# A change to a kernel

A Trainium2 kernel in Tile. Each change is traced through the code before it is run; then its result is given, and at the end why.

## The inputs

From the reference program:

~~~python
D_MODEL = 1024
BATCH = 1
SEQ = 256
DEPTH = 1
DN_HEADS = 8
DN_HEAD_DIM = 128
DN_WIDTH = DN_HEADS * DN_HEAD_DIM
DN_CONV = 5
CHUNK = 64
SC_WIDTH = D_MODEL
SC_CONV = 3
N_BRANCH = 2
IN_SIZES = (3 * DN_WIDTH, DN_WIDTH, 2 * DN_HEADS, 2 * DN_HEADS, 3 * SC_WIDTH, N_BRANCH * D_MODEL)
IN_WIDTH = sum(IN_SIZES)
N_EXPERTS = 32
TOP_K = 4
D_FF = D_MODEL
SWIGLU_LIMIT = 7.0
SWIGLU_ALPHA = 1.702
MOE_BLOCK = 256
EPS = 1e-6
kernel_name = "hybrid_gdn_shortconv_moe_adaln_encoder"
_drawn_inputs = setup_inputs
def setup_inputs(seed: int = 0) -> dict:
    key = jax.random.key(seed)
    ks = jax.random.split(key, 24)
    nrm = lambda k, shape, s: jax.random.normal(k, shape, jnp.float32) * s
    dt = jnp.exp(jax.random.uniform(ks[6], (DEPTH, 2, DN_HEADS), jnp.float32,
                                    math.log(1e-3), math.log(1e-1)))
    return {
        "x": nrm(ks[0], (BATCH, SEQ, D_MODEL), 1.0),
        "c": nrm(ks[1], (BATCH, D_MODEL), 1.0),
        "ada_w": nrm(ks[2], (DEPTH, D_MODEL, 6 * D_MODEL), 0.5 * D_MODEL ** -0.5),
        "ada_b": nrm(ks[3], (DEPTH, 6 * D_MODEL), 0.02),
        "norm1_w": 1.0 + nrm(ks[4], (DEPTH, D_MODEL), 0.02),
        "w_in": nrm(ks[5], (DEPTH, D_MODEL, IN_WIDTH), D_MODEL ** -0.5),
        "conv_qkv_w": nrm(ks[7], (DEPTH, DN_CONV, 3 * DN_WIDTH), DN_CONV ** -0.5),
        "a_log": jnp.log(jax.random.uniform(ks[8], (DEPTH, 2, DN_HEADS), jnp.float32, 1.0, 16.0)),
        "dt_bias": dt + jnp.log(-jnp.expm1(-dt)),
        "onorm_w": 1.0 + nrm(ks[9], (DEPTH, DN_HEAD_DIM), 0.02),
        "w_up_a": nrm(ks[10], (DEPTH, DN_WIDTH, D_MODEL), DN_WIDTH ** -0.5),
        "conv_sc_w": nrm(ks[11], (DEPTH, SC_CONV, SC_WIDTH), SC_CONV ** -0.5),
        "w_out_sc": nrm(ks[12], (DEPTH, SC_WIDTH, D_MODEL), SC_WIDTH ** -0.5),
        "w_o": nrm(ks[13], (DEPTH, D_MODEL, D_MODEL), D_MODEL ** -0.5),
        "norm2_w": 1.0 + nrm(ks[14], (DEPTH, D_MODEL), 0.02),
        "router_w": nrm(ks[15], (DEPTH, D_MODEL, N_EXPERTS), D_MODEL ** -0.5),
        "router_b": nrm(ks[16], (DEPTH, N_EXPERTS), 0.01),
        "moe_w1": nrm(ks[17], (DEPTH, N_EXPERTS, D_MODEL, 2 * D_FF), D_MODEL ** -0.5),
        "moe_b1": nrm(ks[18], (DEPTH, N_EXPERTS, 2 * D_FF), 0.01),
        "moe_w2": nrm(ks[19], (DEPTH, N_EXPERTS, D_FF, D_MODEL), D_FF ** -0.5),
        "moe_b2": nrm(ks[20], (DEPTH, N_EXPERTS, D_MODEL), 0.01),
        "final_norm_w": 1.0 + nrm(ks[21], (D_MODEL,), 0.02),
    }
def setup_inputs(seed=0):
    import zlib
    import numpy as np
    out = dict(_drawn_inputs(seed))
    spreads = {}
    factors = {'norm1_w': 4.619,
     'onorm_w': 63.264,
     'norm2_w': 80.808,
     'router_b': 156.96,
     'moe_b1': 200.0,
     'moe_b2': 200.0,
     'final_norm_w': 21.367}
    for name, (base, spread) in spreads.items():
        noise = np.random.default_rng([zlib.crc32(name.encode()), seed]).standard_normal(out[name].shape)
        drawn = base * np.exp(spread * noise) if base else spread * noise
        out[name] = __import__('jax').numpy.asarray(drawn.astype(out[name].dtype))
    for name, factor in factors.items():
        out[name] = (out[name] * factor).astype(out[name].dtype)
    return out
~~~

## The kernel

This version passes the check below. Parts that the changes do not touch are left out, as marked.

~~~python
from contextlib import ExitStack
from itertools import cycle, zip_longest
import concourse.bass as bass
import concourse.tile as tile
from concourse import mybir
from concourse.bass import ds
from concourse._compat import with_exitstack
from concourse.masks import make_identity
FT = mybir.dt.float32
FR = mybir.dt.float32r
BF = mybir.dt.bfloat16
I32 = mybir.dt.int32
AF = mybir.ActivationFunctionType
OP = mybir.AluOpType
PSUM = bass.MemoryType.PSUM
DRAM = bass.MemoryType.DRAM
T = 256
D = 1024
KT = D // 128
H = 8
NE = 32
# ... lines 22 to 25 left out
NQ = 8
QS = 256
GROUPS = ((2, 2, 2, 2), (3, 1, 2, 2))
FF = 1024
# ... lines 30 to 39 left out
    return bass.AP(tensor=ap.tensor, offset=ap.offset, ap=[[width, n], [1, width]])
def bcast_rows(ap, n, parts=128):
    return bass.AP(tensor=ap.tensor, offset=ap.offset, ap=[[0, parts], [1, n]])
@with_exitstack
def encoder_block(ctx, tc, x, c, ada_w, ada_b, norm1_w, w_in, conv_qkv_w, a_log, dt_bias, onorm_w,
# ... lines 45 to 47 left out
    V, A, G, PE = nc.vector, nc.scalar, nc.gpsimd, nc.tensor
# ... lines 49 to 51 left out
    consts = ctx.enter_context(tc.tile_pool(name="consts", bufs=1))
    dram = ctx.enter_context(tc.tile_pool(name="dram", bufs=1, space=DRAM))
    ident = consts.tile([128, 128], FT, name="ident")
    make_identity(nc, ident)
    ecol = consts.tile([128, 2], FT, name="ecol")
# ... lines 57 to 59 left out
    one_f = consts.tile([128, 128], FT, name="one_f")
# ... lines 61 to 69 left out
    pin = tc.keep_in_program_order
    def rsqrt(dst, src):
        n = src.shape[1]
        G.tensor_tensor(dst, src, half_m.to_broadcast([128, n]), op=OP.pow)
    xv = x[0].rearrange("(t p) d -> p t d", p=128)
    col1 = consts.tile([128, 89], FT, name="col1")
    col2 = consts.tile([128, 120], FT, name="col2")
    mod = consts.tile([128, 48], FT, name="mod")
# ... lines 78 to 83 left out
    keep = ctx.enter_context(tc.tile_pool(name="keep", bufs=1, side="right"))
    pm = ctx.enter_context(tc.tile_pool(name="pm", bufs=1, space=PSUM))
    def bank(tag, bufs, n=512):
        return pm.tile([128, n], FT, name=tag, tag=tag, bufs=bufs)
    accs = cycle(("mm", "dd", "dd", "mm", "mm", "dd"))
    def misc(n=512):
        return pm.tile([128, n], FT, name="misc", tag="pt", bufs=2)
    def acc():
        return pm.tile([128, 512], FT, name="acc", tag=next(accs), bufs=3)
    def w1_bias(pa, bsel, b1c, pss, parts=(0, 1, 2, 3), first=False, pinned=False):
        for c in parts:
            b = 32 * c
            i = PE.matmul(pss[c], bsel[b:b + 32, pa * 128:(pa + 1) * 128], b1c[b:b + 32], start=first, stop=not first,
                          tile_position=(b, 0), skip_group_check=True)
            if pinned:
                tc.keep_in_program_order(i)
# ... lines 100 to 103 left out
        return wk.tile(shape, dt, name=name, tag="hx", bufs=2)
    with ExitStack() as mix:
        late = mix.enter_context(tc.tile_pool(name="late", bufs=1))
        stream = mix.enter_context(tc.tile_pool(name="stream", bufs=1))
        early = ExitStack()
        ep = early.enter_context(tc.tile_pool(name="early", bufs=1, side="right"))
# ... lines 110 to 157 left out
        raw_pool, pinned, raw_more, raw_n = [(ep, 6)], [], [], [0]
        def load_raw(src, col, n, half=None):
# ... lines 160 to 178 left out
        def ada_mm(j):
            w = load_raw(ada_w, j * 256, 256)
            ps = bank("pt", 2)
            for k in range(KT):
                g = (k % 4) * 32
                PE.matmul(ps[g:g + 32, 0:256], crep[:, k, 0:32], w[:, k, :], start=k < 4, stop=k >= 4,
                          tile_position=(0, g), skip_group_check=True)
# ... lines 186 to 213 left out
        def split(job, behind=False):
            if job.parts:
                return
            src = job.cut(job.load())
# ... lines 218 to 251 left out
        def chunk(src, col, n=256):
# ... lines 253 to 263 left out
        def proj(src, col, act, post, lo="vv"):
            ld, box = chunk(src, col), []
            def mm(i):
                def f(wh, wl):
                    if i == 0:
                        box.append(bank("mm", 3))
                    three_pass(box[0][:, i * T:(i + 1) * T], wh, wl, *act())
                return f
# ... lines 272 to 274 left out
        def early_mm(j, parts, tiles, behind=False):
# ... lines 276 to 293 left out
        for j in range(4):
# ... lines 295 to 317 left out
            ks = slice(2 * j, 2 * j + 2)
# ... lines 319 to 326 left out
            for i in range(2):
                wh, wl = (ep.tile([128, 2, 512], FR, name=n, tag=n, bufs=4) for n in ("wh", "wl"))
                src = w[:, :, i * 512:(i + 1) * 512]
# ... lines 330 to 341 left out
        tmp = mix.enter_context(tc.tile_pool(name="dtmp", bufs=8))
# ... lines 343 to 360 left out
            def f():
                for w in what:
                    fetched[w] = fetch(*w)
# ... lines 364 to 416 left out
        dp = ctx.enter_context(tc.tile_pool(name="delta", bufs=1, side="right"))
# ... lines 418 to 469 left out
        def conv_silu(ps, tile0, dst):
            acc = t2("cacc")
            th = t2("cth2")
# ... lines 473 to 511 left out
        def delta2(hp):
            hs = slice(2 * hp, 2 * hp + 2)
            pv = pv_ps.pop(hp)
            rk = rqk[:, 1, hs]
# ... lines 516 to 567 left out
            def f():
                for b in range(b0, b1):
                    n = 31 - b
                    V.tensor_tensor(X1[:, 0:n, 0:b + 1], X2[:, b + 1:32, b:b + 1].to_broadcast([128, n, b + 1]),
                                    E[:, b:b + 1, 0:b + 1].to_broadcast([128, n, b + 1]), op=OP.mult)
                    V.tensor_tensor(E[:, b + 1:32, 0:b + 1], E[:, b + 1:32, 0:b + 1], X1[:, 0:n, 0:b + 1],
                                    op=OP.subtract)
# ... lines 575 to 591 left out
            def f():
                for g in gs:
                    py = bank("dd", 3)
                    m0 = d * 16 + g * 4
                    for j in range(4):
                        PE.matmul(py[:, j * 128:(j + 1) * 128], ed[d][:, g * 4 + j, :], LTf[:, m0 + j, :],
                                  start=True, stop=True)
                    V.tensor_tensor(LTf[:, m0:m0 + 4], py.rearrange("p (m n) -> p m n", m=4), mask_b[d], op=OP.mult)
# ... lines 600 to 670 left out
            def f():
                p = bank("dd", 3)
                for j in range(4):
                    h = 4 * g + j
                    for d in range(2):
                        PE.matmul(p[:, j * 128:(j + 1) * 128], AT[d][:, h, cc], uA[:, d, h, cc],
                                  start=d == 0, stop=d == 1)
                V.tensor_tensor(qs_[:, 4 * g:4 * g + 4, cc], p.rearrange("p (h n) -> p h n", h=4),
                                qs_[:, 4 * g:4 * g + 4, cc], op=OP.add)
                junk = tmp.tile([128, 128], FT, name="junk", tag="junk", bufs=1)
                for j in range(4):
                    h = 4 * g + j
                    A.activation(junk, qs_[:, h, cc], AF.Square, accum_out=osq[:, h, cc:cc + 1])
            return f
        def o_scale(g):
            def f():
                hs = slice(4 * g, 4 * g + 4)
                V.tensor_scalar(fq[:, hs], rqk[:, 0, hs], 128.0 ** -0.5, None, op0=OP.mult)
                V.tensor_tensor(osq[:, hs], osq[:, hs], fq[:, hs], op=OP.mult)
                V.tensor_tensor(osq[:, hs], osq[:, hs], fq[:, hs], op=OP.mult)
                V.tensor_scalar(osq[:, hs], osq[:, hs], 1.0 / 128, EPS, op0=OP.mult, op1=OP.add)
                rsqrt(fl(orr[:, hs]), fl(osq[:, hs]))
                V.tensor_tensor(orr[:, hs], orr[:, hs], fq[:, hs], op=OP.mult)
                for h in range(4 * g, 4 * g + 4):
                    for cc in range(2):
                        if ("aa", "aa")[g][cc] == "a":
                            A.activation(qs_[:, h, cc], qs_[:, h, cc], AF.Copy, scale=orr[:, h, cc:cc + 1])
                        else:
                            V.tensor_scalar(qs_[:, h, cc], qs_[:, h, cc], orr[:, h, cc:cc + 1], None, op0=OP.mult)
# ... lines 700 to 706 left out
            def f():
                sz = fetch("siz_d", hp)
                p = bank("dd", 3)
                for i, cc, o in four:
                    PE.transpose(p[:, o:o + 128], qs_[:, 2 * hp + i, cc], ident)
                ot = t2("ot")
                hs = slice(2 * hp, 2 * hp + 2)
                V.scalar_tensor_tensor(ot, pair(p), onw, sz, op0=OP.mult, op1=OP.mult)
                A.copy(oh_box[0][:, hs], ot)
                V.tensor_tensor(oh_box[1][:, hs], ot, oh_box[0][:, hs].bitcast(FT), op=OP.subtract)
            return f
        yb_box, sb2_box, gbs = [], [], {}
        def yb_alloc():
            raw_more.clear()
            yb_box.append(late.tile([128, KT, T], FR, name="ybh", tag="a8c"))
            yb_box.append(late.tile([128, KT, T], FR, name="ybl", tag="a8d"))
# ... lines 723 to 728 left out
        def ui_jobs(i):
            def post(ps):
                cg = cgs[i]
                V.tensor_tensor(cg, pair(ps), cg, op=OP.mult)
                acc = t2("sacc")
# ... lines 734 to 742 left out
        def bg_jobs(i):
            def post(ps):
                acc = cgs.pop(i)
# ... lines 746 to 774 left out
        def ada_half(lot, q, kh):
# ... lines 776 to 778 left out
            c0 = 2048 + (4 * lot + q) * 512
# ... lines 780 to 812 left out
        def router_load():
            rbox.append(stream.tile([128, KT, 36], FT, name="rw", tag="crep")[:, :, 0:NE])
            rbox.append(consts.tile([128, NE], FT, name="rb"))
            rbox.append(consts.tile([128, 2, 4], FT, name="ssp"))
# ... lines 817 to 819 left out
        def w_half():
# ... lines 821 to 824 left out
            if i == NHALF - 2:
                pair_box.append(wp_box[0].tile([128, 2, 2, 2, 512], FT, name="wst", tag="pair", bufs=1))
# ... lines 827 to 829 left out
        def w1_tile(p, k, m, regs):
            w = w_half()
            src = (moe_w1[0, 2 * p + m:2 * p + m + 1] if p < 2 else moe_w1[0, ds(regs[2 * (p % 2) + m], 1)])
# ... lines 833 to 860 left out
        def load_x1():
            s_box.append(late.tile([128, KT, T], FR, name="sh", tag="a8c"))
            s_box.append(late.tile([128, KT, T], FR, name="sl", tag="a8d"))
            x1_box.append(keep.tile([128, 2, D], FT, name="x1", tag="x1"))
# ... lines 865 to 868 left out
        def route_t(i, ts=(0, 1)):
            def f():
                x1 = x1_box[0]
                if ts[0] == 0:
                    xTs.append(tmp.tile([128, 2, 2, 128], FT, name="xT", tag="t4"))
                xT, n = xTs[i], len(ts)
                p = bank("dd", 3)[:, 0:n * 256].rearrange("p (t k n) -> p t k n", t=n, k=2)
                for j, t in enumerate(ts):
                    for kk in range(2):
                        m = PE.transpose(p[:, j, kk], x1[:, t, (2 * i + kk) * 128:(2 * i + kk + 1) * 128], ident)
                        if n == 1:
                            pin(m)
                if n == 2:
                    A.copy(xT, p)
                else:
                    (V.tensor_copy if "av"[ts[0]] == "v" else A.copy)(xT[:, ts[0]], p[:, 0])
            return f
        def route_m(i, ts=(0, 1)):
            def f():
                if i == 0:
                    pl_box.extend([bank("pt", 2), bank("pt", 2)])
                for t in ts:
                    for kk in range(2):
                        k = 2 * i + kk
                        m = PE.matmul(pl_box[t][:, 0:NE], xTs[i][:, t, kk], rbox[0][:, k],
                                      start=k == 0, stop=k == KT - 1)
                        if i == 3:
                            pin(m)
            return f
# ... lines 898 to 906 left out
        def wo_jobs(i):
            ld, box = chunk(w_o, i * 256), []
            def mm(kh):
                def f(wh, wl):
                    if kh == 0:
                        box.extend([bank("mm", 3), bank("mm", 3)])
                    sh, sl = s_box
                    for t in range(2):
                        o = box[t][:, 0:256]
                        tk = slice(t * 128, (t + 1) * 128)
                        for k4 in range(4):
                            k = 4 * kh + k4
                            PE.matmul(o, sh[:, k, tk], wh[:, k4], start=k == 0, stop=False)
                            PE.matmul(o, sh[:, k, tk], wl[:, k4], start=False, stop=False)
                            PE.matmul(o, sl[:, k, tk], wh[:, k4], start=False, stop=k == KT - 1)
                return f
            def post():
                cs = slice(i * 256, (i + 1) * 256)
                x1 = x1_box[0]
                dx = t2("dx")
                for t in range(2):
                    V.tensor_tensor(dx[:, t], box[t][:, 0:256], gtm_box[0][:, cs], op=OP.mult)
                    V.tensor_tensor(x1[:, t, cs], x1[:, t, cs], dx[:, t], op=OP.add)
                for t in range(2):
                    A.activation(dx[:, t], x1[:, t, cs], AF.Square, accum_out=rbox[2][:, t, i:i + 1])
            return [Job(ld, lambda w, kh=kh: w[:, 4 * kh:4 * kh + 4, :], mm(kh), post if kh else None)
# ... lines 933 to 935 left out
        def nada(n=1):
            return [op for _, op in zip(range(n), ada)]
# ... lines 938 to 947 left out
        nx = lambda it, n: [j for _, j in zip(range(n), it)]
# ... lines 949 to 957 left out
        for i, st in enumerate(steps):
# ... lines 959 to 967 left out
        em.add(list(ada), [o_sum(g, cc) for g in range(2) for cc in range(2)], lambda: prefetch(2), sb2_alloc, router_load, mod_rows)
# ... lines 969 to 973 left out
        for i in range(4):
            if i < 3:
                late_items.append(ahead(*[("sb_d", i + 1)] * (gbe > i + 1), ("siz_d", i + 1)))
            else:
                late_items.append(ahead(("ta_d", 0), ("ta_d", 1)))
# ... lines 979 to 982 left out
        for i in range(3):
            late_items += [wos[i + 1][0], route_t(i), wos[i + 1][1]] + [route_m(i)] * (i < 2)
# ... lines 985 to 991 left out
        for i, it in enumerate(tail):
# ... lines 993 to 997 left out
        def sum_squares():
            V.tensor_reduce(ss2, rbox[2][:, :, 0:3], axis=mybir.AxisListType.X, op=OP.add)
            V.tensor_scalar(ss2, ss2, 1.0 / D, EPS, op0=OP.mult, op1=OP.add)
        ss2 = consts.tile([128, 2], FT, name="ss2")
        def bias_load():
            b1c = dp.tile([128, 512], FT, name="b1c", tag="m2")
            for b in range(4):
                pin(nc.sync.dma_start(b1c[32 * b:32 * b + 32], moe_b1[0][:, 512 * b:512 * b + 512]))
            bsel = tri_ul
            off = 0
            for m, g in enumerate(GROUPS[0]):
                V.tensor_scalar(bsel[:, off:off + 32 * g], ecol[:, 0:1].to_broadcast([128, 32 * g]), float(m), None,
                                op0=OP.is_equal)
                off += 32 * g
            rbox.extend([b1c, bsel])
        pss0, bias_parts = [], []
        def bias0(n, pinned=True):
            if not pss0:
                pss0.extend(acc() for _ in range(4))
# ... lines 1017 to 1025 stand in the diff
        ssp, cbr = rbox[2], rbox[1]
        pin(V.scalar_tensor_tensor(ss2, ssp[:, :, 3], 1.0 / D, ss2, op0=OP.mult, op1=OP.add))
        rs2 = consts.tile([128, 2], FT, name="rs2")
        rsqrt(rs2, ss2)
        lg = consts.tile([128, 2, NE + 4], FT, name="lg")
        V.memset(lg[:, :, NE:NE + 4], -3.0e38)
        for t in range(2):
            pin(V.scalar_tensor_tensor(lg[:, t, 0:NE], pl_box[t][:, 0:NE], rs2[:, t:t + 1], cbr,
                                       op0=OP.mult, op1=OP.add))
    x1 = x1_box[0]
    tap("x1", x1)
    work = ctx.enter_context(tc.tile_pool(name="work", bufs=1))
    moe = ctx.enter_context(tc.tile_pool(name="moe", bufs=1))
    h2h = moe.tile([128, 2, D], FR, name="h2h")
    h2l = moe.tile([128, 2, D], FR, name="h2l")
    def norm_cols(cs):
        for t in range(2):
            A.activation(h2h[:, t, cs], x1[:, t, cs], AF.Copy, scale=rs2[:, t:t + 1])
        for t in range(2):
            pin(V.scalar_tensor_tensor(h2l[:, t, cs], x1[:, t, cs], rs2[:, t:t + 1], h2h[:, t, cs].bitcast(FT),
# ... lines 1046 to 1054 left out
    G.affine_select(out=tri_s, in_=one_f, pattern=[[1, 128]], compare_op=OP.is_gt, fill=0.0,
                    base=0, channel_multiplier=-1)
    tgt = moe.tile([128, NQ, 4], FT, name="tgt")
    G.iota(tgt[:, 0], pattern=[[1, 4]], base=-4, **io)
    for m, (st, b0) in enumerate(((1, 0), (-1, 27), (-1, 13), (1, 14))):
        G.iota(tgt[:, 1:, m], pattern=[[st, NQ - 1]], base=b0, **io)
    erow = moe.tile([128, NE], FT, name="erow")
    G.iota(erow, pattern=[[1, NE]], base=0, **io)
# ... lines 1063 to 1069 stand in the diff
    pidx_i = moe.tile([1, NE], I32, name="pidx_i")
    nov = moe.tile([1, NE + 1], I32, name="nov")
    sel4 = moe.tile([128, 2, 4, NE], FT, name="sel4")
    mr = moe.tile([128, 2, NE + 4], FT, name="mr")
# ... lines 1074 to 1076 left out
    gat = moe.tile([128, 2, 4, NE], FT, name="gat")
    rk = moe.tile([128, 2, NE], FT, name="rk")
    cnt = moe.tile([128, 1], FT, name="cnt")
    key = moe.tile([128, 3], FT, name="key")
    keyr = moe.tile([128, NE], FT, name="keyr")
    def members(q):
        off = 0
        for m, g in enumerate(GROUPS[min(q, 1)]):
            yield 4 * q + m, off, 32 * g
            off += 32 * g
    def bias_rows(q):
        bsel = work.tile([128, QS], FT, name="bsel", tag="bsel", bufs=1)
        for cpos, off, n in members(q):
            V.tensor_copy(bsel[:, off:off + n], perm[:, cpos:cpos + 1].to_broadcast([128, n]))
        return bsel
    prk = misc()
    mx = [moe.tile([128, 8], FT, name=f"mx{t}") for t in range(2)]
    for t in range(2):
        pin(V.max(mx[t], lg[:, t]))
    for t in range(2):
        pin(V.memset(mx[t][:, TOPK:8], -3.0e38))
        pin(V.match_replace(out=mr[:, t], in_to_replace=mx[t], in_values=lg[:, t], imm_value=-3.3e38))
    sel = sel4[:, :, 0]
    pin(V.tensor_tensor(sel, mr[:, :, 0:NE], lg[:, :, 0:NE], op=OP.not_equal))
    tap("lg", lg)
# ... lines 1102 to 1108 stand in the diff
    def spare(tag, cols=512):
        return work.tile([128, cols], FT, name="wst", tag=tag, bufs=2 if tag in ("g", "ysb", "aT") else 1)
    e4 = dp.tile([128, 1024], FT, name="wst", tag="e4")
    for k, m, ts in ((KT - 2, 0, [fw, spare("pg"), spare("pgT")]), (KT - 2, 1, [spare("aT", 1024), spare("aT", 1024)]),
                     (KT - 1, 0, [spare("g"), spare("g"), spare("u"), spare("th")]),
                     (KT - 1, 1, [spare("ysb"), spare("ysb"), e4])):
        c, qs = 0, []
        for t in ts:
            n = t.shape[1]
            nc.sync.dma_start(t, moe_w1[0, m, k * 128:(k + 1) * 128, c:c + n])
# ... lines 1119 to 1126 stand in the diff
            for t in range(2):
                pin(V.tensor_tensor(P[:, t].rearrange("p (m s) -> p m s", m=4),
                                    iota[:, None, 0:64].to_broadcast([128, 4, 64]),
                                    rk[:, t, 0:4, None].to_broadcast([128, 4, 64]), op=OP.is_equal))
            return P
        for t in range(2):
            for cpos, off, n in members(q):
                V.tensor_scalar(P[:, t, off:off + n], iota[:, 0:n], rks[:, 0, t, cpos:cpos + 1], None, op0=OP.is_equal)
        return P
    def gather_part(P, xq, ks):
        p = misc()
        for kk, k in enumerate(ks):
            o = p[:, kk * QS:(kk + 1) * QS]
# ... lines 1140 to 1165 stand in the diff
            for cpos, off, n in members(q):
                V.tensor_scalar(pg[:, t, off:off + n], iota[:, 0:n], rks[:, 0, t, cpos:cpos + 1],
                                rks[:, 1, t, cpos:cpos + 1], op0=OP.is_equal, op1=OP.mult)
# ... lines 1169 to 1175 stand in the diff
    def owners(q):
        return [m for m, g in enumerate(GROUPS[min(q, 1)]) for _ in range(g)]
    def swiglu(n, g_ps, u_ps):
        g = work.tile([128, 512], FT, name="g", tag="g", bufs=2)
        u = work.tile([128, 512], FT, name="u", tag="u", bufs=1)
        th = work.tile([128, 512], FT, name="th", tag="th", bufs=1)
        V.tensor_scalar(g[:n], g_ps[:n], 7.0, None, op0=OP.min)
        A.activation(th[:n], g[:n], AF.Tanh, scale=0.851)
        V.tensor_scalar(u[:n], u_ps[:n], 7.0, -7.0, op0=OP.min, op1=OP.max)
        V.scalar_tensor_tensor(g[:n], u[:n], 1.0, g[:n], op0=OP.add, op1=OP.mult)
        V.scalar_tensor_tensor(g[:n], th[:n], 1.0, g[:n], op0=OP.add, op1=OP.mult)
        return g
# ... lines 1188 to 1226 stand in the diff
        return moe_w2[0, 2 * p + m:2 * p + m + 1] if p < 2 else moe_w2[0, ds(regs[2 * (p % 2) + m], 1)]
    def scaled(ps, c0, n):
        y = work.tile([128, 512], FT, name="ysb", tag="ysb", bufs=2)[:, 0:n]
        V.tensor_tensor(y, ps[:, 0:n], gtf_box[0][:, c0:c0 + n], op=OP.mult)
        return y
    def w2_pair(p, aT, gt, regs, mids={}):
        q, pa = divmod(p, 2)
        own = owners(q)[4 * pa:4 * pa + 4]
        ys = [acc() for _ in range(2)]
        for c in range(4):
            w = []
            for m in range(2):
                t = w_half()
                nc.sync.dma_start(t, w2_rows(p, m, regs)[:, 256 * c:256 * c + 256].rearrange("e (p i) n -> p (e i n)", i=2))
                w.append(t.rearrange("p (i n) -> p i n", i=2))
            for i in range(2):
# ... lines 1243 to 1257 stand in the diff
        c0, n = parts[0][0], sum(n for _, n in parts)
        ys = [acc() for _ in parts]
        nc_ = 2048 // (2 * n)
        for c1 in range(0, 4, nc_):
            w = []
            for m in range(2):
                t = w_half()[:, 0:nc_ * 2 * n].rearrange("p (c i n) -> p c i n", c=nc_, i=2)
                src = w2_rows(p, m, regs)
                for c in range(nc_):
                    nc.sync.dma_start(t[:, c], src[:, 256 * (c1 + c):256 * (c1 + c) + 256, c0:c0 + n]
                                      .rearrange("e (p i) n -> p (e i) n", i=2))
                w.append(t)
            for c in range(nc_):
                for i in range(2):
# ... lines 1272 to 1295 stand in the diff
        V.scalar_tensor_tensor(key[:, 0:1], cnt, 32.0, ecol[:, 0:1], op0=OP.mult, op1=OP.subtract)
        V.scalar_tensor_tensor(keyr, p[:, 0:NE], 32.0, erow, op0=OP.mult, op1=OP.subtract)
        V.tensor_scalar(keyr, keyr, key[:, 0:1], None, op0=OP.is_gt)
        V.tensor_reduce(key[:, 1:2], keyr[:, 4:NE], axis=mybir.AxisListType.X, op=OP.add)
        V.tensor_tensor(key[:, 1:2], key[:, 1:2], ecol[:, 1:2], op=OP.mult)
        V.tensor_scalar(key[:, 2:3], ecol[:, 0:1], 4.0, 0.0, op0=OP.subtract, op1=OP.min)
        V.tensor_tensor(key[:, 1:2], key[:, 1:2], key[:, 2:3], op=OP.add)
        V.tensor_scalar(perm, tgt.rearrange("p q m -> p (q m)"), key[:, 1:2], None, op0=OP.is_equal)
# ... lines 1304 to 1306 left out
            V.scalar_tensor_tensor(ex[:, t], ex[:, t], 1.0, sel[:, t], op0=OP.mult, op1=OP.mult,
                                   accum_out=den[:, t:t + 1])
        V.reciprocal(den, den)
        for t in range(2):
# ... lines 1311 to 1330 stand in the diff
        no = work.tile([128, NE, 8], FT, name="no", tag="u", bufs=1)[0:1]
        V.tensor_tensor(no, ex1[:, :, None].to_broadcast([1, NE, 8]), j32[:, None, :].to_broadcast([1, NE, 8]), op=OP.is_gt)
        nof = moe.tile([1, NE + 1], FT, name="nof")
# ... lines 1334 to 1361 stand in the diff
        c0, n = PARTS[i]
        xv = x1[:, t, c0:c0 + n]
        o = ssf[:, t, i:i + 1]
        junk = work.tile([128, 512], FT, name="junk", tag="th" if eng == "a" else "u", bufs=1)[:, 0:n]
        if eng == "a":
            A.activation(junk, xv, AF.Square, accum_out=o)
        else:
            V.scalar_tensor_tensor(junk, xv, 1.0, xv, op0=OP.mult, op1=OP.mult, accum_out=o)
    def finish_part(xf, i, engs="aa"):
        cs = slice(PARTS[i][0], PARTS[i][0] + PARTS[i][1])
        for t in range(2):
# ... lines 1373 to 1430 stand in the diff
        with tc.For_i(0, NE, 1) as cp:
            pq, gq, ohe = ov[:, 0:2], ov[:, 2:4], ov[:, 4:5]
            V.tensor_copy(pq, rks[:, 0, :, ds(cp, 1)].rearrange("p t e -> p (t e)"))
            V.tensor_copy(gq, rks[:, 1, :, ds(cp, 1)].rearrange("p t e -> p (t e)"))
            V.tensor_copy(ohe, perm[:, ds(cp, 1)])
            e = nc.values_load(pidx_i[0:1, ds(cp, 1)], min_val=0, max_val=NE - 1)
            nb = nc.values_load(nov[0:1, ds(cp, 1)], min_val=0, max_val=8)
            with tc.For_i(0, nb, 1) as b:
# ... lines 1439 to 1445 left out
                p = misc()
                for k in range(KT):
                    n = 0
                    for t in range(2):
                        for hx in (h2h, h2l):
                            PE.matmul(p[:, k * 32:(k + 1) * 32], hx[:, t, k * 128:(k + 1) * 128].bitcast(FT),
                                      Po[:, t], start=n == 0, stop=n == 3, skip_group_check=True)
                            n += 1
                    A.activation(xo[:, k], p[:, k * 32:(k + 1) * 32], AF.Identity, scale=afc[:, k:k + 1],
                                 bias=mod[:, 24 + k:25 + k])
                gto = ov[0:32, 512:768].rearrange("p (t n) -> p t n", t=2)
                p = misc()
                for t in range(2):
                    PE.transpose(p[0:32, t * 128:(t + 1) * 128], Pg[:, t], ident)
                A.copy(gto, p[0:32, 0:T].rearrange("p (t n) -> p t n", t=2))
                aTo = ov[:, 768:1024].rearrange("p (k n) -> p k n", n=32)
                for half in range(2):
                    pss = [acc() for _ in range(2)]
                    for gu in range(2):
                        bs = slice(32 * (2 * gu + half), 32 * (2 * gu + half) + 32)
                        PE.matmul(pss[gu][0:32], ohe[bs].to_broadcast([NE, 32]), b1c[bs],
                                  start=True, stop=False, tile_position=(bs.start, 0), skip_group_check=True)
                    for k in range(KT):
                        wo = wp_box[0].tile([128, 2, 2, 512], FT, name="wst", tag="wst")[:, 0]
                        for gu in range(2):
                            c0 = gu * FF + half * 512
                            nc.sync.dma_start(wo[:, gu], moe_w1[0, ds(e, 1), k * 128:(k + 1) * 128, c0:c0 + 512]
                                              .rearrange("e p n -> p (e n)"))
                        for gu in range(2):
                            PE.matmul(pss[gu][0:32], xo[:, k], wo[:, gu], start=False, stop=k == KT - 1,
                                      skip_group_check=True)
                    act_t(32, swiglu(32, *pss), aTo[:, half * 4:half * 4 + 4, :])
                for half in range(2):
                    y = acc()
                    for f in range(KT):
                        wo = wp_box[0].tile([128, 2, 2, 512], FT, name="wst", tag="wst")[:, 0]
                        nc.sync.dma_start(wo[:, 0], moe_w2[0, ds(e, 1), f * 128:(f + 1) * 128,
                                                           half * 512:(half + 1) * 512]
                                          .rearrange("e p n -> p (e n)"))
                        PE.matmul(y[0:32], aTo[:, f], wo[:, 0], start=f == 0, stop=f == KT - 1,
                                  skip_group_check=True)
                    yo = work.tile([128, 512], FT, name="ysb", tag="ysb", bufs=2)[0:32]
                    V.tensor_tensor(yo, y[0:32], gtf_box[0][0:32, half * 512:(half + 1) * 512], op=OP.mult)
                    combine([gto], [yo], half * 512, 512)
        for i in range(len(PARTS) - 1):
            finish_part(xf, i)
    finish_part(xf, len(PARTS) - 1, "av")
    ss3 = moe.tile([128, 2], FT, name="ss3")
    rs3 = moe.tile([128, 2], FT, name="rs3")
    V.tensor_reduce(ss3, ssf, axis=mybir.AxisListType.X, op=OP.add)
    V.tensor_scalar(ss3, ss3, 1.0 / D, EPS, op0=OP.mult, op1=OP.add)
# ... lines 1497 to 1503 left out
_INS = ['x', 'c', 'ada_w', 'ada_b', 'norm1_w', 'w_in', 'conv_qkv_w', 'a_log', 'dt_bias', 'onorm_w', 'w_up_a',
        'conv_sc_w', 'w_out_sc', 'w_o', 'norm2_w', 'router_w', 'router_b', 'moe_w1', 'moe_b1', 'moe_w2',
        'moe_b2', 'final_norm_w']
_OUTS = [((1, 256, 1024), 'float32')]
def kernel(**inputs):
# ... lines 1509 to 1515 left out
    for name in _INS:
        a = _np.ascontiguousarray(inputs[name])
        arrays[f"in_{name}_dram"] = a
        args.append(nc.dram_tensor(f"in_{name}_dram", a.shape, _mybir.dt.from_np(a.dtype), kind="ExternalInput").ap())
    for i, (shape, dtype) in enumerate(_OUTS):
        dt = _mybir.dt.from_np(_np.dtype(dtype))
        args.append(nc.dram_tensor(f"out_{i}_dram", shape, dt, kind="ExternalOutput").ap())
# ... lines 1523 to 1527 left out
~~~

## The check

Each version is built for the chip and then run in the instruction-level simulator with its race detector on. The run must end, and the outputs must be finite and agree with the reference within bounds. A version can fail by a data race, a semaphore race, a deadlock, NaN or inf, wrong values, a read of memory that it has not written, or a refusal by the build. The simulator fills memory that was never written with NaN and refuses most reads of bytes that still belong to an earlier tile. Tile gives a tile its slot at its first write; tiles of one tag take their slots in the order in which the code first writes them, while other ready work may be reordered; a deadlock over slots is found when the kernel is built.

## Change 1, to the kernel above

~~~diff
--- before.py
+++ after.py
@@ -1017,9 +1017,14 @@
                 bias_parts.extend(range(4))
             w1_bias(0, rbox[4], rbox[3], pss0, bias_parts[:n], True, pinned)
             del bias_parts[:n]
-        nbs = (0, 1, 2, 1)
-        last = [route_t(3, (0,)), lambda: bias0(nbs[0]), route_m(2), sum_squares, route_t(3, (1,)), lambda: bias0(nbs[1], True),
-                route_m(3, (0,)), route_m(3, (1,)), lambda: bias0(nbs[2])]
+        busy_box = []
+        def busy(n):
+            if not busy_box:
+                busy_box.append(bank("mm", 3))
+            for _ in range(n):
+                pin(PE.matmul(busy_box[0][:, 0:128], ident, one_f, start=True, stop=True, skip_group_check=True))
+        last = [route_t(3, (0,)), route_m(2), sum_squares, route_t(3, (1,)), lambda: busy(3),
+                route_m(3, (0,)), route_m(3, (1,)), lambda: bias0(4), lambda: busy(3)]
         em.add(lambda: prefetch(100), *last)
         em.run()
         tap("oh", oh_box[0].bitcast(FT))
@@ -1063,7 +1068,6 @@
     j32 = moe.tile([1, 8], FT, name="j32")
     G.iota(j32, pattern=[[32, 8]], base=0, **io)
     b1c, bsel0 = rbox[3:5]
-    b2c = work.tile([128, 256], FT, name="b2c", tag="bsel", bufs=1)
     fw = moe.tile([128, D], FT, name="fw")
     rks = moe.tile([128, 2, 2, NE], FT, name="rks")
     perm = moe.tile([128, NE], FT, name="perm")
@@ -1102,7 +1106,7 @@
     pin(PE.matmul(prk[:, 0:NE], tri_s, sel[:, 0], start=True, stop=True, skip_group_check=True))
     pin(PE.matmul(prk[:, NE:2 * NE], one_f, sel[:, 0], start=True, stop=False, skip_group_check=True))
     pin(PE.matmul(prk[:, NE:2 * NE], tri_s, sel[:, 1], start=False, stop=True, skip_group_check=True))
-    bias0(1)
+    busy(4)
     norm_cols(slice(0, 256))
     pin(V.scalar_tensor_tensor(rk, prk[:, 0:2 * NE].rearrange("p (t e) -> p t e", t=2), 1.0, sel,
                                op0=OP.add, op1=OP.mult))
@@ -1119,8 +1123,11 @@
             qs += [t[:, o:o + 512] for o in range(0, n, 512)]
             c += n
         pre.setdefault((0, k), []).append(qs)
-    for b in range(4):
-        nc.sync.dma_start(b2c[32 * b:32 * b + 32], moe_b2[0][:, 256 * b:256 * b + 256])
+    held = [pin]
+    def mm(*a, **kw):
+        return held[0](PE.matmul(*a, **kw))
+    def tr(*a, **kw):
+        return held[0](PE.transpose(*a, **kw))
     def slots_of(q):
         P = work.tile([128, 2, QS], FR, name="P", tag="P", bufs=1)
         if q == 0:
@@ -1140,26 +1147,15 @@
             n = 0
             for t in range(2):
                 for hx in (h2h, h2l):
-                    i = PE.matmul(o, hx[:, t, k * 128:(k + 1) * 128], P[:, t],
+                    mm(o, hx[:, t, k * 128:(k + 1) * 128], P[:, t],
                                   start=n == 0, stop=n == 3, skip_group_check=True)
                     n += 1
-                    if len(ks) == 1:
-                        pin(i)
             if k % 2:
                 V.tensor_scalar(xq[:, k], o, afc[:, k:k + 1], mod[:, 24 + k:25 + k], op0=OP.mult, op1=OP.add)
             else:
                 A.activation(xq[:, k], o, AF.Identity, scale=afc[:, k:k + 1], bias=mod[:, 24 + k:25 + k])
     def xq_tile():
         return work.tile([128, KT, QS], FT, name="XT", tag="XT", bufs=1)
-    def gather(P, mids={}):
-        xq = xq_tile()
-        for k2 in range(KT // 2):
-            if k2 in mids:
-                mids[k2]()
-            gather_part(P, xq, (2 * k2, 2 * k2 + 1))
-        if KT // 2 in mids:
-            mids[KT // 2]()
-        return xq
     def gates_of(q):
         pg = work.tile([128, 2, QS], FT, name="pg", tag="pg", bufs=1)
         for t in range(2):
@@ -1169,7 +1165,7 @@
         p = misc()
         for pa in range(2):
             for t in range(2):
-                PE.transpose(p[:, (pa * 2 + t) * 128:(pa * 2 + t + 1) * 128], pg[:, t, pa * 128:(pa + 1) * 128], ident)
+                tr(p[:, (pa * 2 + t) * 128:(pa * 2 + t + 1) * 128], pg[:, t, pa * 128:(pa + 1) * 128], ident)
         gt = work.tile([128, 2, 2, 128], FT, name="pgT", tag="pgT", bufs=1)
         A.copy(gt, p.rearrange("p (a t n) -> p a t n", a=2, t=2))
         return gt
@@ -1188,39 +1184,39 @@
     def act_t(n, g, dst):
         p = misc()
         for f in range(4):
-            PE.transpose(p[:, f * 128:f * 128 + n], g[:n, f * 128:(f + 1) * 128], ident[:n, :n])
+            tr(p[:, f * 128:f * 128 + n], g[:n, f * 128:(f + 1) * 128], ident[:n, :n])
         A.activation(dst, p.rearrange("p (f n) -> p f n", f=4)[:, :, :n], AF.Copy, scale=0.5)
-    def w1_pair(p, xq, bsel, pss, regs, mid):
+    def w1_pair(p, xq, bsel, pss, regs, mids):
         q, pa = divmod(p, 2)
         own = owners(q)[4 * pa:4 * pa + 4]
         if p:
-            w1_bias(pa, bsel, b1c, pss, first=True)
+            w1_bias(pa, bsel, b1c, pss, first=True, pinned=True)
         for k in range(KT):
             w = w1_load(p, k, regs)
             for c in range(4):
                 for j in range(4):
-                    pin(PE.matmul(pss[c][j * 32:(j + 1) * 32], xq[:, k, (4 * pa + j) * 32:(4 * pa + j + 1) * 32],
+                    mm(pss[c][j * 32:(j + 1) * 32], xq[:, k, (4 * pa + j) * 32:(4 * pa + j + 1) * 32],
                                   w[own[j] % 2][c], start=False, stop=k == KT - 1,
-                                  tile_position=(0, 32 * j), skip_group_check=True))
+                                  tile_position=(0, 32 * j), skip_group_check=True)
             if p == 0 and k < KT - 2:
                 gather_part(P0, xq, (k + 2,))
-            if k == 3:
-                mid()
+            for f in mids.get(k, ()):
+                f()
         return [swiglu(128, pss[half], pss[2 + half]) for half in range(2)]
-    def to_ff(gs, hold=lambda i: i):
+    def to_ff(gs):
         aT = work.tile([128, KT, 128], FT, name="aT", tag="aT", bufs=2)
         for half in range(2):
             ps = misc()
             for i in range(4):
                 c0 = 256 * (i // 2) + i % 2
-                hold(PE.transpose(ps[:, i * 128:(i + 1) * 128], gs[half][:, c0:c0 + 255:2], ident))
+                tr(ps[:, i * 128:(i + 1) * 128], gs[half][:, c0:c0 + 255:2], ident)
             A.activation(aT[:, 4 * half:4 * half + 4], ps.rearrange("p (f n) -> p f n", f=4), AF.Copy, scale=0.5)
         return aT
-    def combine(gt, ysb, c0, n, hold=lambda i: i):
+    def combine(gt, ysb, c0, n):
         for t in range(2):
             p = misc()
             for pa in range(len(ysb)):
-                hold(PE.matmul(p[:, 0:n], gt[pa][:, t], ysb[pa], start=pa == 0, stop=pa == len(ysb) - 1))
+                mm(p[:, 0:n], gt[pa][:, t], ysb[pa], start=pa == 0, stop=pa == len(ysb) - 1)
             xv = x1[:, t, c0:c0 + n]
             V.tensor_tensor(xv, xv, p[:, 0:n], op=OP.add)
     def w2_rows(p, m, regs):
@@ -1243,15 +1239,12 @@
                 f = 2 * c + i
                 for h in range(2):
                     for j in range(4):
-                        pin(PE.matmul(ys[h][j * 32:(j + 1) * 32], aT[:, f, j * 32:(j + 1) * 32],
+                        mm(ys[h][j * 32:(j + 1) * 32], aT[:, f, j * 32:(j + 1) * 32],
                                       w[own[j] % 2][:, i, 512 * h:512 * h + 512], start=f == 0, stop=f == KT - 1,
-                                      tile_position=(0, 32 * j), skip_group_check=True))
-            if c in mids:
-                mids[c]()
-        def finish(hold=lambda i: i):
-            for h in range(2):
-                combine([gt[:, pa]], [scaled(ys[h], 512 * h, 512)], 512 * h, 512, hold)
-        return finish
+                                      tile_position=(0, 32 * j), skip_group_check=True)
+            for f in mids.get(c, ()):
+                f()
+        return [lambda h=h, y=scaled(ys[h], 512 * h, 512): combine([gt[:, pa]], [y], 512 * h, 512) for h in range(2)]
     def w2_cols(p, parts, aT, gt, regs, mids={}):
         q, pa = divmod(p, 2)
         own = owners(q)[4 * pa:4 * pa + 4]
@@ -1272,24 +1265,22 @@
                     f = 2 * (c1 + c) + i
                     for y, (o, no) in zip(ys, parts):
                         for j in range(4):
-                            pin(PE.matmul(y[j * 32:(j + 1) * 32, 0:no], aT[:, f, j * 32:(j + 1) * 32],
+                            mm(y[j * 32:(j + 1) * 32, 0:no], aT[:, f, j * 32:(j + 1) * 32],
                                           w[own[j] % 2][:, c, i, o - c0:o - c0 + no], start=f == 0, stop=f == KT - 1,
-                                          tile_position=(0, 32 * j), skip_group_check=True))
-                if c1 + c in mids:
-                    mids[c1 + c]()
+                                          tile_position=(0, 32 * j), skip_group_check=True)
+                for f in mids.get(c1 + c, ()):
+                    f()
         for y, (o, no) in zip(ys, parts):
-            combine([gt[:, pa]], [scaled(y, o, no)], o, no, pin)
+            combine([gt[:, pa]], [scaled(y, o, no)], o, no)
     gtf_box = []
-    def route_rest():
-        gtf = dp.tile([128, D], FT, name="gtf", tag="e4")
-        gtf_box.append(gtf)
+    def route_counts():
         for t in range(2):
             V.tensor_copy(sel4[:, t, 1:4], sel4[:, t, 0:1].to_broadcast([128, 3, NE]))
         p = misc()
-        PE.matmul(p[:, 0:NE], one_f, sel4[:, 0, 1], start=True, stop=False, skip_group_check=True)
-        PE.matmul(p[:, 0:NE], one_f, sel4[:, 1, 1], start=False, stop=True, skip_group_check=True)
-        for t in range(2):
-            PE.matmul(p[:, NE:NE + 1], sel4[:, t].rearrange("p b e -> p (b e)"), one_f[:, 0:1],
+        mm(p[:, 0:NE], one_f, sel4[:, 0, 1], start=True, stop=False, skip_group_check=True)
+        mm(p[:, 0:NE], one_f, sel4[:, 1, 1], start=False, stop=True, skip_group_check=True)
+        for t in range(2):
+            mm(p[:, NE:NE + 1], sel4[:, t].rearrange("p b e -> p (b e)"), one_f[:, 0:1],
                       start=t == 0, stop=t == 1, skip_group_check=True)
         V.tensor_copy(cnt, p[:, NE:NE + 1])
         V.tensor_scalar(ecol[:, 1:2], ecol[:, 0:1], 4.0, None, op0=OP.is_ge)
@@ -1311,20 +1302,22 @@
             V.tensor_scalar(gat[:, t], ex[:, t, None, :].to_broadcast([128, 4, NE]), den[:, t:t + 1], None, op0=OP.mult)
         p = misc()
         for t in range(2):
-            PE.transpose(p[0:NE, t * 128:(t + 1) * 128], rk[:, t], ident)
-            PE.transpose(p[:, (2 + t) * 128:(3 + t) * 128], gat[:, t].rearrange("p b e -> p (b e)"), ident)
+            tr(p[0:NE, t * 128:(t + 1) * 128], rk[:, t], ident)
+            tr(p[:, (2 + t) * 128:(3 + t) * 128], gat[:, t].rearrange("p b e -> p (b e)"), ident)
         rT = work.tile([NE, 2, 128], FT, name="rT", tag="ysb", bufs=2)
         A.copy(rT, p[0:NE, 0:256].rearrange("p (t n) -> p t n", t=2))
         gT = work.tile([128, 2, 128], FT, name="gT", tag="ysb", bufs=2)
         A.copy(gT, p[:, 256:512].rearrange("p (t n) -> p t n", t=2))
+        return rT, gT
+    def route_order(rT, gT):
         p = misc()
         for i, src in enumerate((rT, gT)):
             for t in range(2):
-                PE.matmul(p[:, (2 * i + t) * NE:(2 * i + t + 1) * NE], src[0:NE, t], perm[0:NE], start=True, stop=True)
+                mm(p[:, (2 * i + t) * NE:(2 * i + t + 1) * NE], src[0:NE, t], perm[0:NE], start=True, stop=True)
         V.tensor_copy(rks, p[:, 0:4 * NE].rearrange("p (i t e) -> p i t e", i=2, t=2))
         p = misc()
-        PE.matmul(p[0:1, 0:NE], ecol[0:NE, 0:1], perm[0:NE], start=True, stop=True)
-        PE.matmul(p[0:1, NE:2 * NE], cnt[0:NE], perm[0:NE], start=True, stop=True)
+        mm(p[0:1, 0:NE], ecol[0:NE, 0:1], perm[0:NE], start=True, stop=True)
+        mm(p[0:1, NE:2 * NE], cnt[0:NE], perm[0:NE], start=True, stop=True)
         V.tensor_copy(pidx_i, p[0:1, 0:NE])
         ex1 = moe.tile([1, NE], FT, name="ex1")
         V.tensor_tensor(ex1, p[0:1, NE:2 * NE], capr[0:1], op=OP.subtract)
@@ -1334,28 +1327,44 @@
         V.tensor_reduce(nof[:, 0:NE], no, axis=mybir.AxisListType.X, op=OP.add)
         V.tensor_reduce(nof[:, NE:NE + 1], nof[:, 0:NE], axis=mybir.AxisListType.X, op=OP.add)
         V.tensor_copy(nov, nof)
-        for h in range(2):
+    def gate_rows(h):
+            if h == 0:
+                gtf_box.append(dp.tile([128, D], FT, name="gtf", tag="e4"))
+            gtf = gtf_box[0]
             p = misc()
             for k in range(4):
-                PE.matmul(p[:, 128 * k:128 * k + 128], mod[:, 40 + 4 * h + k:41 + 4 * h + k].to_broadcast([128, 128]), ident,
+                mm(p[:, 128 * k:128 * k + 128], mod[:, 40 + 4 * h + k:41 + 4 * h + k].to_broadcast([128, 128]), ident,
                           start=True, stop=True, skip_group_check=True)
             A.copy(gtf[:, 512 * h:512 * h + 512], p)
+    def second_bias():
+        both = work.tile([128, 512], FT, name="b2", tag="th", bufs=1)
+        b2c, gT = both[:, 0:256], both[:, 256:512].rearrange("p (t n) -> p t n", t=2)
+        for b in range(4):
+            nc.scalar.dma_start(b2c[32 * b:32 * b + 32], moe_b2[0][:, 256 * b:256 * b + 256])
+        p = misc()
+        for t in range(2):
+            tr(p[:, t * 128:(t + 1) * 128], gat[:, t].rearrange("p b e -> p (b e)"), ident)
+        A.copy(gT, p[:, 0:256].rearrange("p (t n) -> p t n", t=2))
         for b in range(4):
             bs = slice(32 * b, 32 * b + 32)
-            V.tensor_tensor(b2c[bs], b2c[bs], gtf[bs, 256 * b:256 * b + 256], op=OP.mult)
-        for t in range(2):
-            for b in range(4):
-                p = misc()
-                PE.matmul(p[:, 0:256], gT[32 * b:32 * b + 32, t], b2c[32 * b:32 * b + 32], start=True, stop=True,
-                          tile_position=(32 * b, 0), skip_group_check=True)
-                xv = x1[:, t, b * 256:(b + 1) * 256]
-                V.tensor_tensor(xv, xv, p[:, 0:256], op=OP.add)
+            V.tensor_tensor(b2c[bs], b2c[bs], gtf_box[0][bs, 256 * b:256 * b + 256], op=OP.mult)
+        def rows(t, bs):
+            def f():
+                for b in bs:
+                    p = misc()
+                    mm(p[:, 0:256], gT[32 * b:32 * b + 32, t], b2c[32 * b:32 * b + 32], start=True, stop=True,
+                       tile_position=(32 * b, 0), skip_group_check=True)
+                    xv = x1[:, t, b * 256:(b + 1) * 256]
+                    V.tensor_tensor(xv, xv, p[:, 0:256], op=OP.add)
+            return f
+        return [rows(t, bs) for t in range(2) for bs in ((0, 1), (2, 3))]
     P0 = slots_of(0)
     xq = xq_tile()
     for k2 in range(1, 4):
         norm_cols(slice(256 * k2, 256 * k2 + 256))
     for k in range(2):
         gather_part(P0, xq, (k,))
+    busy(2)
     PARTS = ((0, 512), (512, 256), (768, 256))
     ssf = moe.tile([128, 2, len(PARTS)], FT, name="ssf")
     def square(t, i, eng="a"):
@@ -1373,58 +1382,77 @@
             square(t, i, engs[t])
         for t in range(2):
             V.tensor_tensor(xf[:, t, cs], x1[:, t, cs], fw[:, cs], op=OP.mult)
-    def final_row():
-        for h, tag in enumerate(("pg", "P")):
-            row = work.tile([128, 512], FT, name="row", tag=tag, bufs=1)[0:1]
-            nc.sync.dma_start(row, bass.AP(tensor=final_norm_w.tensor, offset=final_norm_w.offset + 512 * h,
-                                           ap=[[D, 1], [1, 512]]))
-            p = misc()
-            PE.matmul(p, one_f[0:1], row, start=True, stop=True)
-            A.copy(fw[:, 512 * h:512 * h + 512], p)
-    aTs, gts, regs, gs, bsel = {}, {}, [None] * NQ, {}, bsel0
+    def final_row(h):
+        row = work.tile([128, 512], FT, name="row", tag="u", bufs=1)[0:1]
+        nc.scalar.dma_start(row, bass.AP(tensor=final_norm_w.tensor, offset=final_norm_w.offset + 512 * h,
+                                       ap=[[D, 1], [1, 512]]))
+        p = misc()
+        mm(p, one_f[0:1], row, start=True, stop=True)
+        A.copy(fw[:, 512 * h:512 * h + 512], p)
+    aTs, gts, regs, gs, bsel, sums = {}, {}, [None] * NQ, {}, bsel0, {}
     NP = 2 * NQ
-    def first_product(p):
-        nonlocal xq, bsel
+    Ps, turned = {}, []
+    def first_product(p, mids):
         q, pa = divmod(p, 2)
-        nxt = []
         if pa == 0 and q:
             _, regs[q] = nc.values_load_multi_w_load_instructions(
                 pidx_i[0:1, 4 * q:4 * q + 4], engines=[mybir.EngineType.SP], min_val=0, max_val=NE - 1)
-        def mid():
-            if p == 2:
-                final_row()
-            if pa == 1:
-                gts[q] = gates_of(q)
-                if q + 1 < NQ:
-                    nxt.append(slots_of(q + 1))
-        gs[p] = w1_pair(p, xq, bsel, [acc() for _ in range(4)] if p else pss0, regs[q], mid)
+        gs[p] = w1_pair(p, xq, bsel, pss0 if p == 0 else [acc() for _ in range(4)], regs[q], mids)
+    def turn(p):
+        aTs[p] = to_ff(gs.pop(p))
+    def gates(q):
+        gts[q] = gates_of(q)
+    def slots(q):
+        Ps[q] = slots_of(q)
+    def second_product(p, mids):
+        sums[p] = w2_pair(p, aTs.pop(p), gts[p // 2], regs[p // 2], mids)
+    for p in range(NP):
+        q, pa = divmod(p, 2)
+        at = {k: [] for k in range(KT)}
+        for i, f in enumerate(sums.pop(p - 2, ())):
+            at[i].append(f)
+        if p == 1:
+            at[1].append(lambda: route_order(*turned))
+            at[6].append(lambda: turn(0))
+        if p == 2:
+            at[4].append(lambda: final_row(0))
+            at[5].append(lambda: final_row(1))
+        if p == 3:
+            at[2].append(lambda: turned.extend(second_bias()))
+            for i in range(4):
+                at[4 + i].append(lambda i=i: turned[2 + i]())
+        if pa:
+            at[4 - (p == 3)].append(lambda: gates(q))
+            if q + 1 < NQ:
+                at[3].append(lambda: slots(q + 1))
+        first_product(p, at)
         if p == 0:
-            route_rest()
-        if nxt:
-            xq = gather(nxt.pop())
-            bsel = bias_rows(q + 1)
-    def second_product(p, mids={}):
-        return w2_pair(p, aTs.pop(p), gts[p // 2], regs[p // 2], mids)
-    for p in range(NP - 1):
-        first_product(p)
+            turned.extend(route_counts())
         if p == 4:
             n_over = nc.values_load(nov[0:1, NE:NE + 1], min_val=0, max_val=8 * NE)
             pin(V.memset(warm, 0.0))
             pin(A.activation(warm, warm, AF.Tanh))
             pin(G.memset(half_m, -0.5))
         if p:
-            second_product(p - 1)()
-        aTs[p] = to_ff(gs.pop(p))
-    first_product(NP - 1)
-    def turn():
-        aTs[NP - 1] = to_ff(gs.pop(NP - 1), pin)
-    finish = second_product(NP - 2, {1: turn})
+            at = {c: [] for c in range(4)}
+            if p == 1:
+                for h in range(2):
+                    at[h].append(lambda h=h: gate_rows(h))
+            if pa and q + 1 < NQ:
+                xq = xq_tile()
+                for c in range(4):
+                    at[c].append(lambda c=c: gather_part(Ps[q + 1], xq, (2 * c, 2 * c + 1)))
+            at[1 if p == NP - 1 else 2].append(lambda: turn(p))
+            second_product(p - 1, at)
+            if pa and q + 1 < NQ:
+                bsel = bias_rows(q + 1)
     xf = work.tile([128, KT, QS], FT, name="XT", tag="XT", bufs=1).rearrange("p (t a) b -> p t (a b)", t=2)
-    last = (NP - 1, aTs[NP - 1], gts[NQ - 1], regs[NQ - 1])
-    w2_cols(last[0], PARTS[0:2], *last[1:], {0: lambda: finish(pin)})
+    last = (aTs[NP - 1], gts[NQ - 1], regs[NQ - 1])
+    w2_cols(NP - 1, PARTS[0:2], *last, {i: [f] for i, f in enumerate(sums.pop(NP - 2))})
     for i in range(2):
         finish_part(xf, i)
-    w2_cols(last[0], PARTS[2:3], *last[1:])
+    w2_cols(NP - 1, PARTS[2:3], *last)
+    held[0] = lambda i: i
     with tc.If(n_over > 0):
         ov = work.tile([128, KT, 128], FT, name="over", tag="aT", bufs=2).rearrange("p b n -> p (b n)")
         V.tensor_tensor(rks[:, 0], rks[:, 0], capr[:, None, :].to_broadcast([128, 2, NE]), op=OP.subtract)
~~~

### Trace

1. The hunks, in order.
- 1017: the four bias matmuls become one `bias0(4)`; new `busy(n)` writes one `bank("mm", 3)` tile, `busy_box[0]`.
- 1063: `b2c` leaves tag `bsel`.
- 1102: `bias0(1)` becomes `busy(4)`.
- 1119: the `moe_b2` load goes; `mm`, `tr` pin the TensorE instructions issued through them, through `held[0]`.
- 1140 to 1272: `gather` is removed; `mids` become lists; `w1_bias` is pinned; `w2_pair` calls `scaled` at once (tag `ysb`, 2 slots) and returns deferred `combine` calls (tag `pt`, 2 banks).
- 1272 to 1334: `route_rest` splits into `route_counts`, `route_order`, `gate_rows` (tag `e4`), `second_bias` (tag `th`, 1 slot); `busy(2)` after the first gathers.
- 1373: `final_row(h)` on tag `u`; the loop over p is rescheduled (tags `P`, `XT`, `bsel`, `pg`, `pgT`, `aT`, `g`); pinning ends before `tc.If`.

2. Can the `busy` tile have an `mm` bank? PSUM holds `mm` 3, `dd` 3, `pt` 2, all 8 banks. `accs = cycle(("mm", "dd", "dd", "mm", "mm", "dd"))`. The printed `acc()` calls start with `pss0`: mm, dd, dd, mm. `busy_box[0]` is first written in `busy(3)`, before `bias0(4)`, and last written in `busy(2)`, before `w1_pair(0)`. So `mm` holds busy, `pss0[0]`, `pss0[3]`: 3 of 3. The `wo_jobs` pair `bank("mm", 3)` is read by `post`, and `route_t(3)` reads the `x1` columns that `post` writes, so those banks are released before `busy(3)`. The next `mm` request is p=1, after `busy(2)`. It fits with no bank to spare.

3. Bias coverage: `bias_parts` is [0,1,2,3], `bias_parts[:4]` takes all four with `start=first` True, each into its own bank; `w1_pair(0)` continues with `start=False`. `busy` writes only its own bank, [128,128] fp32 from SBUF `ident` and `one_f`, and nobody reads it.

4. Accumulator rotation. p=1 `pss`: mm, dd, mm, dd; `ys(0)`: dd, mm; p=2 `pss`: mm, dd, mm, dd; `ys(1)`: dd, mm; p=3: mm, dd, mm, dd. At `w1_bias(1)`: `mm` needs two of three; one was busy's, the second comes from `pss0[0]` after `swiglu(128, pss[0], pss[2])`. `swiglu(0)` needs `g`, `u`, `th`, held by `spare` weights for k=7, freed by the k=7 matmuls earlier on TensorE. `ys` banks are released by `scaled`, written in the same call, which step 6 follows.

5. Tag `g` (2 slots), `aT` (2 slots). `gs[0]` holds both `g` slots until `turn(0)` at p=1, k=6; `swiglu(1)` follows k=7. `turn(p)` sits at c=2 of `second_product(p-1)`, before `swiglu(p+1)`. `aT`: `aTs[0]` written p=1 k=6 (spares freed at p=0 k=6), read through `w2_pair(0)`; `aTs[1]` takes the second slot at c=2; `aTs[2]` at c=2 of `w2_pair(1)` reuses the slot of `aTs[0]`, finished. Two slots suffice; for p=15 the turn at c=1 reuses that of `aTs[13]`.

6. Tag `ysb` (2 slots), in order of first write: two spares (read p=0 k=7), `rT`, `gT` (`route_counts`, after `w1_pair(0)`), read last in `route_order` at p=1 k=1. The second `gT` lives in `both`, tag `th`, so the first is not held to p=3. Then y0, y1 of `w2_pair(0)`, read by `combine` at p=2 k=0 and k=1; y0, y1 of `w2_pair(1)` come after `first_product(2)`. At the end, `sums[14]` is consumed at c=0 and c=1 of `w2_cols`, where n = 768, `nc_` = 2048 // 1536 = 1, c1 = 0..3, so both keys fire before its two `scaled` calls. `sums[13]` is popped at p=15. In the `mids` loop `f` is rebound, and `f = 2 * c + i` resets it each trip. Each new pair finds both slots read.

7. Single-slot tags.
- `th`: `swiglu(2)`'s tile, then `both` (p=3 k=2), last read by `turned[5]` at k=7, emitted inside the loop before `swiglu(3)`. `turned` is [rT, gT] at `route_order(*turned)`, later six entries; indices 2..5 are the four `rows`.
- `u`: `no` (p=1 k=1), `swiglu(1)`, `row` h=0 (p=2 k=4), `row` h=1 (k=5), `swiglu(2)`; each is read before the next is written.
- `P`: `P0` last read at p=0 k=5; `Ps[q+1]` written at k=3 of p=2q+1, read in that p's `second_product`.
- `XT`: the new `xq` is first written at c=0 of `second_product`, after `w1_pair(p)` ended k=7; the lambdas run within the same iteration and see it. c=0..3 write k=0..7.
- `pgT`: `gts[q]` is written at k=4 (k=3 for p=3) of p=2q+1. The old `gts[q-1]` is last read by the `combine` of `sums[2q-1]`, at k=0, 1 of the same p. Earlier, so no cycle.
- `bsel`: written after `second_product`, old tile read at `w1_bias(p)`.
- `e4`: spare read at p=0 k=7; `gtf` written at c=0, 1 of `w2_pair(0)`, before `scaled` reads it.

8. Who writes before the moved reads? `rks`, `pidx_i`, `nov`: `route_order`, p=1 k=1; read by `slots(1)` k=3, `gates(0)` k=4, `regs[1]` at p=2, `n_over` at p=4. `perm`, `gat`: `route_counts`. `fw`: spare weights until p=0 k=6, rewritten at p=2, read in `finish_part`. `b2c`: four DMAs cover 128 partitions, columns 0:256; `gT` columns 256:512 by `A.copy`. `pre` weights for p=1 do not need registers (`p < 2`).

9. Legality. `nc.scalar.dma_start` is a plain fp32 copy on a hardware-descriptor queue. `V.tensor_tensor(b2c[bs], b2c[bs], gtf_box[0][bs, ...])` starts both inputs at partition 32b. The `rows` matmul has `tile_position=(32 * b, 0)` matching its operands, each into its own `misc()` tile, so two row tiles never share a bank at the same time.

10. Tag `pt` under pinning: every `misc()` tile is written by TensorE and drained by VectorE or ScalarE right after in the code. `prk` holds one bank until `rk`, `pl_box` is drained by `lg`. In `gather_part` with two ks, ScalarE reads columns 0:256 while TensorE writes 256:512 of one bank; Tile serialises such pairs within a tile. Could a drain be stuck behind a waiting instruction on its queue? The ScalarE DMA for `row` waits on the `u` slot, released by `swiglu(1)` on VectorE, which precedes it; `row` h=1 waits on the h=0 matmul, pinned earlier. With all TensorE work in code order and every release above preceding its request, no cycle forms.

11. The weight slots: most of the body of `w_half` and the body of `w1_load` (within lines 821 to 860) are left out. Loads for p≥2 wait on `regs`, now ready at p=1 k=1; weights of `w2_pair(0)` are requested after that. The number of `w_half` calls is unchanged; their order at the tail has `w2_pair(14)` after `first_product(15)` as before.

12. Values: all additions to `x1` (bias rows at p=3, combines) come after `norm_cols`, and before `finish_part`; `scaled` columns match `combine` columns 512h. `sums[0..14]` are each consumed once, p=15 through `w2_cols`.

13. Weighing. No printed line gives a fault. The remaining risk is a slot deadlock from the full pinning with unprinted allocations. The riskiest new access is `gtf` and the deferred `ysb` tiles, closed by `at[h].append(lambda h=h: gate_rows(h))` and `at[i].append(f)` at k=0, 1; the tightest count is `mm`, closed by the last `busy(2)` standing before p=1. The version is expected to pass.

Verdict before the run: it passes the check (chance of passing: 66 in 100).

### Result

The version passed the check.

## Why change 1 passed

A near version failed with a data race:

~~~text
PsumBankConflict: PSUM bank conflict (core 0): PE WRITE(misc_6014) and the earlier PE WRITE(misc_6014) both use PSUM bank 6, partitions 0-31, and nothing orders them: the earlier instruction is PE instruction #3634 and engine PE is only synchronized with PE instructions through #3597. PSUM collision: two Tensor Engine matmuls from different row tiles (stationary operands at SBUF partitions 0 and 32, tiling mode 32x128) write the same PSUM bank quadrant (partitions 0-127 and 0-127) without ordering. The PE array runs different row tiles of one tiling mode concurrently; on trn2 this is NRT error 1004 (PSUM_COLLISION) at 4 or more fp32 columns per matmul and silently wrong sums at 1-2 columns.
[cut]
~~~

From that version to this one:

~~~diff
--- before.py
+++ after.py
@@ -1351,10 +1351,10 @@
         def rows(t, bs):
             def f():
-                p = misc()
-                for i, b in enumerate(bs):
-                    mm(p[:, 256 * i:256 * i + 256], gT[32 * b:32 * b + 32, t], b2c[32 * b:32 * b + 32], start=True, stop=True,
+                for b in bs:
+                    p = misc()
+                    mm(p[:, 0:256], gT[32 * b:32 * b + 32, t], b2c[32 * b:32 * b + 32], start=True, stop=True,
                        tile_position=(32 * b, 0), skip_group_check=True)
-                xv = x1[:, t, 512 * (bs[0] // 2):512 * (bs[0] // 2) + 512]
-                V.tensor_tensor(xv, xv, p, op=OP.add)
+                    xv = x1[:, t, b * 256:(b + 1) * 256]
+                    V.tensor_tensor(xv, xv, p[:, 0:256], op=OP.add)
             return f
         return [rows(t, bs) for t in range(2) for bs in ((0, 1), (2, 3))]
~~~

The version holds because each second-bias matmul in `rows` gets a PSUM tile of its own. These matmuls take their stationary operand from `gT[32 * b:32 * b + 32, t]` with `tile_position=(32 * b, 0)`, so each b is a different row tile, and each writes all 128 output partitions. The line that keeps this safe is `p = misc()` inside `for b in bs:`: 8 matmuls, 8 tiles, each drained by VectorE before its bank is given out again.

The near version took one `misc()` for two b and wrote `p[:, 256 * i:256 * i + 256]`. The message names one tile on both sides, `misc_6014`, bank 6, with stationary operands at partitions 0 and 32, which is likely the pair `bs = (0, 1)`.

The rule stands in the message and in the Trainium skill, "PSUM — Partial Sum Buffer": different row tiles may not write one bank and quadrant at the same time, and software must order them. Disjoint columns do not help. The pin in `mm` fixed only the issue order, and the array runs row tiles concurrently. At 256 columns per matmul the near version would likely end with error 1004 on trn2 (not run on a chip).

The trace in hindsight. Step 9 decided it: "each into its own `misc()` tile, so two row tiles never share a bank", the very access the near version broke. Step 13 did not rank it, naming `gtf`, `ysb` and `mm` instead. Two steps are wrong in a detail, without effect on the verdict. Step 11 calls `regs` ready at p=1 k=1: what `route_order` writes there is `pidx_i`, and `regs[1]` is loaded at the start of `first_product(2)`, as step 8 has it. Step 12 puts all additions to `x1` before `finish_part`: the `combine` of `w2_cols(NP - 1, PARTS[2:3], *last)` and the one under `tc.If` come after `finish_part(xf, 0)` and `finish_part(xf, 1)`, so the claim holds only for the last `finish_part` of each column range. Step 2 rested partly on left-out lines: only the printed `acc()` calls fix the start of the cycle, and its count of 3 of 3 `mm` banks depends on that. Step 11 left the bodies of `w_half` and `w1_load` open. The run does not confirm that count, but it shows that neither gap hid a fault, and it settles the slot deadlock feared under full pinning in steps 10 and 13: the build found no cycle.

To carry over. When matmuls with `tile_position=(32 * b, 0)` are moved or regrouped, check that each row tile writes its own PSUM tile: separate columns of one bank and a pin in program order do not keep two row tiles apart.
